# A change to a kernel

A Trainium2 kernel in raw Bass. Each change is traced through the code before it is run; then its result is given, and at the end why.

## The inputs

From the reference program:

~~~python
D_MODEL = 1024
BATCH = 1
SEQ = 256
DEPTH = 2
D_CONV_A = 512
CONV_A_WIDTH = 3
D_CONV_B = 512
CONV_B_WIDTH = 31
N_HEADS = 16
HEAD_DIM = 64
D_ATTN = N_HEADS * HEAD_DIM
BLOCK_Q = 128
N_GROUPS = 4
EXPERTS_PER_GROUP = 8
N_EXPERTS = N_GROUPS * EXPERTS_PER_GROUP
TOP_K = 2
D_EXPERT = 512
ROW_CHUNK = 256
LN_EPS = 1e-5
DEEPNORM_ALPHA = (2 * DEPTH) ** 0.25
DEEPNORM_BETA = (8 * DEPTH) ** -0.25
N_EVEN = (DEPTH + 1) // 2
N_ODD = DEPTH // 2
D_IN_EVEN = 3 * D_CONV_A + 2 * D_CONV_B
D_MIX_EVEN = D_CONV_A + D_CONV_B
RMS_EPS = 1e-6
ROPE_THETA = 500000.0
SSD_HEAD_DIM = 64
SSD_D_INNER = D_MODEL
SSD_HEADS = SSD_D_INNER // SSD_HEAD_DIM
SSD_GROUPS = 4
SSD_D_STATE = 128
SSD_CONV = 4
SSD_CHUNK = 256
SSD_CONV_DIM = SSD_D_INNER + 2 * SSD_GROUPS * SSD_D_STATE
DIL_PAIRS = ((128, 1), (512, 4), (2048, 16))
DIL_HEAD_DIM = 64
DIL_HEADS_PER_GROUP = 8
DIL_HEADS = DIL_HEADS_PER_GROUP * len(DIL_PAIRS)
DIL_QKV = DIL_HEADS * DIL_HEAD_DIM
MOBA_HEAD_DIM = 64
def setup_inputs(seed=0):
    out = dict(first_inputs(seed))
    for name, value in second_inputs(seed + 1).items():
        if name != "x":
            out[name + "_2"] = value
    return out
def setup_inputs(seed=0):
    import zlib
    import numpy as np
    out = dict(_drawn_inputs(seed))
    spreads = {}
    factors = {'even_conv_b_bias': 3.97,
     'even_norm_b_b': 7.411,
     'router_group_b': 8.0,
     'router_expert_b': 6.291,
     'even_conv_b_2': 6.188,
     'even_q_norm_2': 8.0,
     'even_k_norm_2': 8.0,
     'odd_norm_w_2': 5.751,
     'odd_q_norm_2': 8.0,
     'odd_k_norm_2': 8.0}
    for name, (base, spread) in spreads.items():
        noise = np.random.default_rng([zlib.crc32(name.encode()), seed]).standard_normal(out[name].shape)
        drawn = base * np.exp(spread * noise) if base else spread * noise
        out[name] = jnp.asarray(drawn.astype(out[name].dtype))
    for name, factor in factors.items():
        out[name] = (out[name] * factor).astype(out[name].dtype)
    return out
~~~

## The kernel

This version passes the check below. Parts that the changes do not touch are left out, as marked.

~~~python
from contextlib import ExitStack
import numpy as np
import concourse.bass as bass
from concourse import mybir
F32 = mybir.dt.float32
I32 = mybir.dt.int32
ALU = mybir.AluOpType
ACT = mybir.ActivationFunctionType
AX = mybir.AxisListType.X
P = 128
TOK = 256
D = 1024
KT = D // P
# ... lines 14 to 17 left out
QUAD = 4
QUADS = EXPERTS // QUAD
# ... lines 20 to 25 left out
QUAD_CHUNKS = 3 * QUAD
# ... lines 27 to 49 left out
CONV, MOE0, STICK, MOE1, SSD, MOBA = range(6)
# ... lines 51 to 55 left out
    at, out = 0, {}
# ... lines 57 to 77 left out
def constants(c):
    r = np.arange(P)
    row, col = r[:, None], r[None, :]
    def put(name, value, at=0):
# ... lines 82 to 84 left out
    put("ident", row == col)
# ... lines 86 to 113 left out
def build(nc, a, out, first=0, last=5):
    on = range(first, last + 1)
    turns = [n for n in TURNS if int({"x": n[1:], "h": n[1:], "q": "4" if n in
             ("qk0", "qk1", "qk2") else "5"}[n[0]]) in on]
    turn = {n: k for k, n in enumerate(turns)}
    base, at = {}, 0
# ... lines 120 to 122 left out
    in_ring = [g for g in range(at) if not any(g - base[n] in EXTRA for n in (MOE0, MOE1)
# ... lines 124 to 129 left out
    place_of, loads_of, before_in = {}, {}, {}
    held, loaded = {}, [0] * RING
    for g in in_ring:
        n, from_ = seq[g], seq[g] if g < late else seq[late]
        b = (from_ + (n - from_) % LATE_RING) % RING
# ... lines 135 to 142 stand in the diff
    ctx = ExitStack()
    with ctx:
        def sb(name, words, dt=F32):
            return ctx.enter_context(nc.sbuf_tensor(name, [P, words], dt))
        sems = {}
        def sem(name):
            if name not in sems:
                sems[name] = ctx.enter_context(nc.semaphore(name))
            return sems[name]
# ... lines 152 to 158 left out
        ps = ctx.enter_context(nc.psum_tensor("ps", [P, 8, 512], F32))
        def bank(b):
            return ps[:, b, :]
        def C(name):
            return con[:, CONST[name][0]:CONST[name][1]]
        class Region:
            def __init__(self, at=0, whole=None, size=ARENA):
                self.at, self.whole, self.size = at, arena if whole is None else whole, size
# ... lines 167 to 171 left out
        ident, ones = C("ident"), C("ones")
        x = x_w[:, :].rearrange("p (t c) -> p t c", t=2)
        xT = xT_w.rearrange("p (k t) -> p k t", k=KT)
        lnr = ln_w.rearrange("p (r c) -> p r c", r=2)
# ... lines 176 to 181 left out
        mv = sm(4, "p (t s) -> p t s", t=2)
        rstd = sm(2, "p (t s) -> p t s", t=2)
# ... lines 184 to 211 left out
        moved_T = sem("moved_T")
        x_ready = [sem(f"x_ready{t}") for t in range(2)]
# ... lines 214 to 218 left out
        def wait_x(eng, stage, tiles=(0, 1)):
            for t in tiles:
# ... lines 221 to 224 left out
                else:
                    eng.wait_ge(x_ready[t], stage - first)
# ... lines 227 to 239 left out
            def run(self, ins):
                self.add(ins)
                self.settle()
        r = Region()
        cv_mixT = r(KT * TOK, "p (k t) -> p k t", k=KT)
# ... lines 245 to 357 left out
        def layer_no(stage):
            return sum(s in on for s in (MOE0, MOE1) if s <= stage)
# ... lines 360 to 375 left out
        def _(sp):
# ... lines 377 to 379 left out
            def load(g, src):
                if before_in[g] is not None:
                    sp.wait_ge(chunk_done, before_in[g] + 1)
                sp.dma_start(slots[slot(g)], src).then_inc(w_in[slot(g)], 16)
# ... lines 384 to 387 left out
            def experts(stage, layer):
# ... lines 389 to 394 left out
                for j in order:
                    if j == QUAD_CHUNKS - 1:
                        g, src = b0 + j, expert_chunk(layer, 0, j)
                        sp.wait_ge(sem("half_done"), half_no(stage, "first"))
# ... lines 399 to 417 left out
                    elif j == SPARE:
                        sp.wait_ge(sem("logits"), layer_no(stage))
# ... lines 420 to 424 left out
                src = expert_chunk(layer, 1, QUAD_CHUNKS - 1)
# ... lines 426 to 430 left out
                with sp.Fori(2, QUADS) as i:
                    for j in range(QUAD_CHUNKS):
                        b = slot(b0 + QUAD_CHUNKS + j)
                        sp.wait_ge(chunk_done, i * QUAD_CHUNKS + (b0 + j - RING + 1))
                        src = expert_chunk(layer, i, j)
# ... lines 436 to 440 left out
                        else:
                            sp.dma_start(slots[b], src).then_inc(w_in[b], 16)
# ... lines 443 to 483 left out
            sp.wait_ge(x_ready[0], len(on))
            sp.dma_start(out_v[:, 0, :], x[:, 0, :]).then_inc(sem("out_stored"), 16)
            if MOBA in on:
                sp.wait_ge(sem("x_half"), 2 * sum(n < SSD for n in on) + 1)
            else:
                sp.wait_ge(x_ready[1], len(on))
            sp.dma_start(out_v[:, 1, 0:512], x[:, 1, 0:512]).then_inc(sem("out_stored"), 16)
            sp.wait_ge(x_ready[1], len(on))
# ... lines 492 to 494 left out
        def _(pool):
            step = Steps(pool, "pool_step")
            def rotate(grp, gains):
                mul = ALU.mult
                for w in range(2):
# ... lines 500 to 520 left out
                    part = rope_words(grp)
                    for n, (a_, f) in enumerate(((x1, cos), (x2, sin), (x2, cos), (x1, sin))):
                        step.add(pool.tensor_tensor(part[:, n], a_, f, mul))
                    step.settle()
                    step.add(pool.tensor_tensor(x1, part[:, 0], part[:, 1], ALU.subtract))
                    step.add(pool.tensor_tensor(x2, part[:, 2], part[:, 3], ALU.add))
                    step.settle()
                    pool.sem_inc(sem("at_qk"), 1)
            pool.wait_ge(const_in, 32)
            for n, stage in enumerate(on):
                if stage in (CONV, STICK):
                    if n:
                        for t in range(2):
                            pool.wait_ge(x_ready[t], n)
                    for k, v in enumerate((a["ln_mix_g"], a["ln_mix_b"])):
                        pool.dma_start(lnr[:, k, :], v[stage // 2:stage // 2 + 1, :]
                                       .broadcast_to([P, D])).then_inc(ln_in, 16)
                gains = C("qk4") if stage == SSD else C("qk5")
                if stage == SSD:
                    if first < SSD:
                        pool.wait_ge(sem("late_in"), 16 * ((first == CONV) + (first < STICK) + 1))
                    rotate(0, gains)
                    rotate(1, gains)
                    rotate(2, gains)
                if stage == MOBA:
                    rotate(g_no(3), gains)
                    rotate(g_no(4), gains)
        @block.tensor
        def _(pe):
            def transposes(name, src, ready=lambda t, kk: None, tiles=(0, 1), at=range(4)):
                for b in [2 * t + kk for t in tiles for kk in range(2)]:
                    t, kk = b // 2, b % 2
                    ready(t, kk)
                    for j in range(4):
                        k = 4 * kk + j
                        ins = pe.transpose(bank(at[b])[:, j * P:(j + 1) * P],
                                           src[:, t, k * P:(k + 1) * P], ident)
                    ins.then_inc(transposed, 1)
            def wait_T(name, n=4):
                pe.wait_ge(moved_T, 4 * turn[name] + n)
            def normed(stage):
                def ready(t, kk):
                    if kk == 0 and stage != first:
                        pe.wait_ge(sem("x_half"), 2 * (stage - first - 1) + t + 1)
                    elif stage != first or kk == 0:
                        wait_x(pe, stage, (t,))
                return ready
            def channels(g, b0):
                arrive(pe, g)
                w = slot8[slot(g)]
                for m in range(4):
                    o = ps[:, b0 + m // 2, (m % 2) * TOK:(m % 2 + 1) * TOK]
                    for k in range(KT):
                        ins = pe.matmul(o, w[:, k, m * P:(m + 1) * P], xT[:, k, :],
                                        start=(k == 0), stop=(k == KT - 1))
                ins.then_inc(chunk_done, 1)
            def tokens(g, b0):
                arrive(pe, g)
                w = slot8[slot(g)]
                for t in range(2):
                    for k in range(KT):
                        ins = pe.matmul(bank(b0 + t), xT[:, k, t * P:(t + 1) * P], w[:, k, :],
                                        start=(k == 0), stop=(k == KT - 1))
                ins.then_inc(chunk_done, 1)
            def keep_warm(n):
                for _ in range(n):
                    pe.matmul(ps[:, 5, 0:TOK], ident, con[:, 0:TOK], start=True, stop=True,
                              skip_group_check=True)
            def residual(t, n):
                pe.matmul(bank(2 * t + n), C("alpha"), x[:, t, n * 512:(n + 1) * 512],
                          start=True, stop=False, skip_group_check=True)
            def output_tile(g0, n_chunks, mixT, c, t, parts=(0, 1), ks=range(4)):
                if t == 0:
                    arrive(pe, g0 + c)
                w = slot4[slot(g0 + c)]
                for n in parts:
                    for k in ks:
                        ins = pe.matmul(bank(2 * t + n), mixT[:, 4 * c + k, t * P:(t + 1) * P],
                                        w[:, k, n * 512:(n + 1) * 512],
                                        start=(c == 0 and k == 0),
                                        stop=(c == n_chunks - 1 and k == 3),
                                        skip_group_check=True)
                if t == 1 and n == 1:
                    ins.then_inc(chunk_done, 1)
                elif t == 0 and c == n_chunks - 1:
                    ins.then_inc(tile_out, 1)
                return ins
            def output(g0, n_chunks, mixT, first_chunk=0, before=lambda c, t: None):
                for c in range(first_chunk, n_chunks):
                    for t in range(2):
                        before(c, t)
                        output_tile(g0, n_chunks, mixT, c, t)
            def conv_mixers():
                g = base[CONV]
                pe.wait_ge(sem("padded"), 1)
                for _ in range(4):
                    pe.matmul(ps[:, 7, 0:TOK], xT[:, 0, 0:P], xT[:, 0, :], start=True, stop=True,
                              skip_group_check=True)
                transposes("x0", x, lambda t, kk: wait_x(pe, CONV, (t,)))
# ... lines 620 to 622 left out
                for k0, k1 in PIECES:
                    if k0:
                        pe.wait_ge(sem("piece_in" if k1 < KT else "late_in"), 16)
                    for m in range(4):
                        for k in range(k0, k1):
                            ins = pe.matmul(ps[:, m, 0:TOK], w[:, k, m * P:(m + 1) * P],
                                            xT[:, k, :], start=(k == 0), stop=(k == KT - 1),
# ... lines 630 to 645 left out
                output_tile(g + 5, 2, cv_mixT, 0, 0, parts=(0,), ks=(0, 1))
                pe.wait_ge(sem("cv_stages"), 4)
                output_tile(g + 5, 2, cv_mixT, 0, 0, parts=(0,), ks=(2, 3))
                pe.wait_ge(sem("cv_centred"), 1)
                for m in range(4):
                    ins = pe.matmul(ps[:, 7, 0:TOK], C("mean"), cv_sq[:, m, :],
                                    start=(m == 0), stop=(m == 3))
                ins.then_inc(sem("cv_summed"), 1)
# ... lines 654 to 661 stand in the diff
                    ins = pe.matmul(ps[:, 4 + 2 * which + j // 2, (j % 2) * TOK:(j % 2 + 1) * TOK],
                                    ident[0:16, r:r + 1].broadcast_to([16, P]),
                                    C("ln_ffn")[0:16, :], start=True, stop=True)
                return ins
            def moe_round(tag, rnd, chunk, arrived, peeled, place, closing=None, counted=None):
# ... lines 667 to 685 left out
                def quad(i, chunk_at, opening=False, closing=None):
                    def spin(b, n=SPINS):
                        if not opening:
                            for _ in range(n):
                                pe.matmul(ps[:, b, 0:TOK], ident, x[:, 0, 0:TOK],
                                          start=True, stop=True, skip_group_check=True)
                    def up(e):
                        if e >= 2:
                            pe.wait_ge(s("hidden_turned"), i * QUAD + (n2 * QUAD + e - 1))
                        for half in range(2):
# ... lines 696 to 702 left out
                            arrived(pe, i, j)
                            w = chunk_at(j)
                            for k in range(4):
# ... lines 706 to 716 left out
                                if opening and j == 0 and k == 1:
                                    ins.then_inc(sem("half_done"), 1)
# ... lines 719 to 723 left out
                    def turn_hidden(e):
                        pe.wait_ge(s("hidden"), i * QUAD + (n2 * QUAD + e + 1))
                        pe.transpose(ps[:, 4 + e % 2, 0:P], hid[:, e % 2, :],
                                     ident).then_inc(s("turning"), 1)
# ... lines 728 to 754 left out
                    for k in range(4):
                        arrived(pe, i, 2 * QUAD + k)
                        w = chunk_at(2 * QUAD + k)
                        for n in range(2):
# ... lines 759 to 769 left out
                            if closing and k == 3 and n == 0:
                                ins.then_inc(sem("half_done"), 1)
# ... lines 772 to 804 left out
            def experts(stage, layer):
                no, name = layer_no(stage), f"x{stage}"
                rw = C("router_w").rearrange("p (l k n) -> p l k n", l=2, k=KT)
                def router(t):
                    for k in range(KT):
                        if t == 0 and k % 4 == 0:
                            wait_T(name, 1 + k // 4)
                        elif k == 0:
                            pe.wait_ge(sem("router_fed"), no)
                        elif k == 4:
                            wait_T(name)
                        ins = pe.matmul(ps[:, 6, t * 36:(t + 1) * 36],
                                        xT[:, k, t * P:(t + 1) * P], rw[:, layer, k, :],
# ... lines 818 to 820 left out
                transposes(name, x, normed(stage), (0,))
                for t in range(2):
                    pe.matmul(ps[:, 6, t * 36:(t + 1) * 36], ones[32:33, :],
                              con[32:33, rb:rb + 36], start=(t == 0), stop=False,
                              skip_group_check=True)
                router(0)
                wait_x(pe, stage, (0,))
                residual(0, 0)
                transposes(name, x, normed(stage), (1,))
                router(1).then_inc(sem("logits"), 1)
                residual(0, 1)
                wait_x(pe, stage, (1,))
                residual(1, 0)
                residual(1, 1)
                for _ in range(FRONT_SPINS):
                    pe.matmul(ps[:, 7, 0:TOK], ident, con[:, 0:TOK], start=True, stop=True,
                              skip_group_check=True)
# ... lines 838 to 846 left out
                def arrived(eng, i, j):
                    opening = isinstance(i, int) and i == 0
                    if j == TAIL:
                        eng.wait_ge(sem("m_tail_in"), i * 16 + (16 * QUADS * layer + 16))
                    elif not opening:
                        g = b0 + QUAD_CHUNKS + j
                        eng.wait_ge(w_in[slot(g)], i * (16 * QUAD_CHUNKS // RING)
                                    + 16 * (seq[g] // RING + 1 - QUAD_CHUNKS // RING))
                    elif j in EXTRA:
                        if j == EXTRA[0]:
                            eng.wait_ge(sem("m_extra_in"), 16 * (len(EXTRA) - 1) * (layer + 1))
                        elif j == SPARE:
                            eng.wait_ge(sem("m_spare_in"), 16 * (layer + 1))
                    else:
                        arrive(eng, b0 + j)
# ... lines 862 to 866 left out
                def closing(which):
                    if which == 0 or stage != MOE0 or not turned_raw:
                        norm_rows(layer, which).then_inc(sem("ln_rows"), 1)
                moe_round("m", layer, chunk_done, arrived,
# ... lines 871 to 873 left out
                keep_warm(7 if stage == MOE0 else 9)
# ... lines 875 to 877 left out
                with nc.body(f"pe_more_{layer}", valid_engines=[pe.engine]):
                    pe.sem_inc(sem(f"m{layer}_more_chunk"), 1)
# ... lines 880 to 891 left out
            def stick_breaking():
                g = base[STICK]
                def ready(t, kk):
                    if kk:
                        pe.wait_ge(sem("norm_act"), raw_roots + 3 + t)
                    else:
                        pe.wait_ge(sem("x_half"), 2 * (STICK - first - 1) + t + 1)
                transposes("x2", x, ready if turned_raw else normed(STICK))
# ... lines 900 to 902 left out
                def quarter(c, q):
# ... lines 904 to 907 left out
                    if c < 5:
                        for k in range(KT):
                            ins = pe.matmul(ps[:, 6 + q // 2, (q % 2) * TOK:(q % 2 + 1) * TOK],
                                            w[:, k, q * P:(q + 1) * P], xT[:, k, :],
                                            start=(k == 0), stop=(k == KT - 1))
                    else:
                        t = q // 2
                        for k in range(4 * (q % 2), 4 * (q % 2) + 4):
                            ins = pe.matmul(bank(6 + t), xT[:, k, t * P:(t + 1) * P], w[:, k, :],
# ... lines 917 to 923 stand in the diff
                    elif k == 4:
                        pe.wait_ge(sem("residual_in"), (2 if CONV in on else 0) + 2 - t)
# ... lines 926 to 932 stand in the diff
                    if k == 3 and t == 1:
                        ins.then_inc(sem("half_done"), 1)
                    return ins
                def z(pr):
                    if pr:
# ... lines 938 to 948 left out
                def later(pr):
                    if pr == 0 and first < STICK:
                        pe.wait_ge(sem("late_in"), 16 * ((first == CONV) + 1))
# ... lines 952 to 983 left out
                wait_x(pe, STICK)
# ... lines 985 to 988 left out
                for t in range(2):
                    for k in range(KT):
                        ins = pe.matmul(bank(4 + t), xT[:, k, t * P:(t + 1) * P], w[:, k, :],
# ... lines 992 to 1035 left out
                mix(6)
                out(1, 4)
                later(7)
                out(0, 4)
                out(0, 5)
                out(0, 6)
# ... lines 1042 to 1048 stand in the diff
            def half(kind, g, part, b, ks=range(KT)):
                if part == 0 and ks[0] == 0:
                    if b in holder:
                        pe.wait_ge(sem("at_proj"), holder[b])
                    projected[0] += 1
                    holder[b] = projected[0]
                    arrive(pe, g)
                w = slot8[slot(g)]
                if kind == "gate":
                    ms = (2 * part, 2 * part + 1)
                    if len(ks) < KT:
                        ms = ms[0:1] if ks[0] == 0 else ms[1:]
                    for m in ms:
                        for k in range(KT):
                            ins = pe.matmul(ps[:, b + part, (m % 2) * TOK:(m % 2 + 1) * TOK],
                                            w[:, k, m * P:(m + 1) * P], xT[:, k, :],
                                            start=(k == 0), stop=(k == KT - 1))
                else:
                    for k in ks:
                        ins = pe.matmul(bank(b + part), xT[:, k, part * P:(part + 1) * P],
                                        w[:, k, :], start=(k == 0), stop=(k == KT - 1))
                if part == 1 and ks[-1] == KT - 1:
                    ins.then_inc(chunk_done, 1)
            def seven(g, n):
# ... lines 1073 to 1089 left out
                x1, x2 = xT[:, :, 0:P], xT[:, :, P:TOK]
# ... lines 1091 to 1113 left out
            def attention(grp, ahead, extra=None, opening=False, fills=None, turned=None):
                taken_up = projected[0]
                def ready(t, kk):
# ... lines 1117 to 1120 left out
                parts = [(g, n) for kind, g in ahead if kind != "gate" for n in range(7)]
                begun = []
# ... lines 1123 to 1200 left out
            def ssd_dilated():
                g = base[SSD]
                def ready(t, kk):
                    pe.wait_ge(sem(f"h_ready{t}"), kk + 1)
# ... lines 1205 to 1212 left out
                if first < SSD:
                    pe.wait_ge(sem("late_in"), 16 * ((first == CONV) + (first < STICK) + 1))
# ... lines 1215 to 1295 left out
                parts = [(g + 6 + c, n) for c in range(3) for n in range(7)]
# ... lines 1297 to 1332 left out
            def block_attention():
                g = base[MOBA]
                def ready(t, kk):
                    pe.wait_ge(sem(f"h_ready{t}"), (2 if SSD in on else 0) + kk + 1)
# ... lines 1337 to 1373 left out
                output_tile(g + 8, 2, mixT12, 1, 1, parts=(0,)).then_inc(tile_out, 1)
# ... lines 1375 to 1382 left out
        def _(act):
# ... lines 1384 to 1389 left out
            def move_T(name, dst, scale=1.0, banks=None, order=range(4), moved=moved_T,
                       at=range(4)):
                for b in banks or (0, 1):
                    act.wait_ge(transposed, 4 * turn[name] + order.index(b) + 1)
                    kk = b % 2
                    act.activation(dst[:, 4 * kk:4 * kk + 4, (b // 2) * P:(b // 2 + 1) * P],
                                   bank(at[b]).rearrange("p (k c) -> p k c", k=4), ACT.Copy,
                                   scale=scale).then_inc(moved, 1)
# ... lines 1398 to 1407 left out
            def conv_mixers():
                g = base[CONV]
                move_T("x0", xT, banks=(0, 2))
                for c in range(2):
                    done(g + c)
                    src = bank(6).rearrange("p (m t) -> p m t", m=2) if c else ps[:, 0:2, 0:TOK]
# ... lines 1414 to 1424 left out
                act.activation(cv_a.rearrange("p (b m) t -> p b (m t)", b=2), two_banks(4),
                               ACT.Copy).then_inc(sem("cv_act_out"), 1)
                taps = C("conv_a").rearrange("p (m k) -> p m k", m=4)
                act.wait_ge(sem("cv_stages"), 1)
                for m in range(4):
                    act.activation(cv_y[:, m, :], cv_apad[:, m, 0:TOK], ACT.Copy,
# ... lines 1431 to 1435 left out
                for m in range(4):
                    act.activation(cv_mixT[:, 4 + m, :], cv_g[:, m, :], ACT.Silu,
# ... lines 1438 to 1441 left out
                if MOE0 not in on:
                    root(1, 1)
            def moe_round(tag, rnd, chunk, first_chunk):
# ... lines 1445 to 1449 left out
                def move_xg(count, ks=slice(4, 8), words=slice(0, 512)):
                    act.wait_ge(s("gathered"), count)
                    act.activation(xg[:, ks, :],
                                   ps[:, 7, words].rearrange("p (k s) -> p k s", s=P),
                                   ACT.Copy).then_inc(s("xg_high"), 1)
# ... lines 1455 to 1458 left out
                def quad(i, closing=False):
                    def move_hidden(e):
                        act.wait_ge(s("turning"), i * QUAD + (n2 * QUAD + e + 1))
                        act.activation(hidT[:, e, :], ps[:, 4 + e % 2, 0:P],
                                       ACT.Copy).then_inc(s("hidden_turned"), 1)
# ... lines 1464 to 1470 left out
                    act.activation(back, ps[:, 4, 0:TOK], ACT.Copy).then_inc(s("back_moved"), 1)
# ... lines 1472 to 1474 left out
                    if closing:
                        act.wait_ge(sem("ln_rows"), 2 * rnd + 1)
                        act.activation(lnr[:, 0, :].rearrange("p (n c) -> p n c", n=2),
                                       two_banks(4), ACT.Copy).then_inc(sem("ln_gain_moved"), 1)
                        act.wait_ge(sem("half_done"), half_no((MOE0, MOE1)[rnd], "last"))
                    else:
                        act.wait_ge(chunk, i * QUAD_CHUNKS + (first_chunk + QUAD_CHUNKS))
                    act.activation(yg[:, 0:512], bank(6), ACT.Copy).then_inc(s("yg_moved"), 1)
                with act.Fori(0, QUADS - 1 if main else QUADS) as i:
                    quad(i)
                if main:
                    quad(QUADS - 1, closing=True)
            def experts(stage, layer):
# ... lines 1488 to 1496 stand in the diff
                act.activation(dexp[:, :, 0], gap, ACT.Exp).then_inc(sem("exp_out"), 1)
                silu_table()
                moe_round("m", layer, chunk_done, base[stage])
                act.wait_ge(sem("m_counted"), layer + 1)
                n = act.value_load(cnt_i[0:1, :], min_val=0, max_val=TOK)
# ... lines 1502 to 1509 left out
            def stick_breaking():
                g = base[STICK]
                if turned_raw:
                    for t in range(2):
                        roots[0] += 1
                        act.wait_ge(sem("norm_dve"), roots[0])
                        act.activation(x[:, t, 512:], bank(2 * t + 1), ACT.Identity,
                                       bias=shift[:, t, 0:1], scale=rstd[:, t, 0:1])\
                            .then_inc(sem("norm_act"), 1)
                    cols = C("ffn_cols")
                    for b in (0, 2):
                        act.wait_ge(transposed, 4 * turn["x2"] + b + 1)
                        for k in range(4):
                            ins = act.activation(
                                xT[:, k, (b // 2) * P:(b // 2 + 1) * P],
                                bank(b)[:, k * P:(k + 1) * P], ACT.Identity,
                                bias=cols[:, KT + k:KT + k + 1], scale=cols[:, k:k + 1])
                        ins.then_inc(moved_T, 1)
                else:
                    move_T("x2", xT)
                def take(c):
# ... lines 1531 to 1533 left out
                    if kind == 2:
                        ins = act.activation(sk_v[:, :, half * 512:(half + 1) * 512],
                                             two_banks(b), ACT.Copy)
                    else:
                        m = KT * kind + 4 * half
                        ins = act.activation(
                            sk_qk[:, m:m + 4].rearrange("p (b m) t -> p b (m t)", b=2),
                            two_banks(b), ACT.Copy, scale=1.0 if kind else 0.125)
# ... lines 1542 to 1660 left out
            def spread(grp):
                act.activation(at_wx[grp % 2].rearrange("p t (h d) -> p (t h) d", d=64),
                               at_wt[:, grp].rearrange("p t h -> p (t h)").unsqueeze(2)
                               .broadcast_to([P, 16, 64]), ACT.Copy).then_inc(sem("at_wx"), 1)
            def rms(stage):
                for t in range(2):
                    wait_x(act, stage, (t,))
                    act.activation(junk[:, t, :], x[:, t, :], ACT.Square,
                                   accum_out=mv[:, t, 0:1]).then_inc(sem("h_sq"), 1)
                    root(1, 2 + t)
            def move_scaled(name, column, moved=moved_T):
                act.wait_ge(transposed, 4 * turn[name] + 2)
# ... lines 1673 to 1675 left out
                ins.then_inc(moved, 1)
            def ssd_dilated():
                g = base[SSD]
                rms(SSD)
                if first < SSD:
                    act.wait_ge(sem("late_in"), 16 * ((first == CONV) + (first < STICK) + 1))
# ... lines 1682 to 1689 left out
                for c in range(4):
# ... lines 1691 to 1693 left out
                    for m in range(4):
                        src = ps[:, 4 + 2 * (c % 2) + m // 2, (m % 2) * TOK:(m % 2 + 1) * TOK]
# ... lines 1696 to 1794 left out
        def _(dve):
            step = Steps(dve, "dve_step")
            mul, add, sub, eq = ALU.mult, ALU.add, ALU.subtract, ALU.is_equal
# ... lines 1798 to 1800 left out
            def move_T(name, dst, banks=(2, 3), column=None, order=range(4), at=range(4),
                       gain=None):
                for b in banks:
                    kk = b % 2
                    dve.wait_ge(transposed, 4 * turn[name] + order.index(b) + 1)
                    o = dst[:, 4 * kk:4 * kk + 4, (b // 2) * P:(b // 2 + 1) * P]
                    i = bank(at[b]).rearrange("p (k c) -> p k c", k=4)
                    if gain is not None:
                        ins = dve.tensor_scalar(o, i, gain, 0.125, mul, mul)
                    elif column is None:
                        ins = dve.tensor_copy(o, i)
                    else:
                        f = column[:, 4 * kk:4 * kk + 4].unsqueeze(2).broadcast_to([P, 4, P])
                        ins = dve.tensor_tensor(o, i, f, mul)
                    ins.then_inc(moved_T, 1)
# ... lines 1816 to 1827 left out
            def root_end(o, n, at=0):
                v, y, w = root_parts(o, at)
                dve.wait_ge(sem("norm_act"), n)
                if o.shape[1] == 1:
                    step.run(dve.scalar_tensor_tensor(w, v, y, y, mul, mul))
                    step.run(dve.tensor_scalar(o, w, 1.5, y, add, mul))
                    return
                step.run(dve.tensor_tensor(w, v, y, mul))
                step.run(dve.tensor_tensor(w, w, y, mul))
                step.run(dve.scalar_tensor_tensor(o, w, 1.5, y, add, mul))
            def inv_root(o, i, scale, eps):
                root_end(o, root_begin(o, i, scale, eps))
            def add_residual(stage, t, b):
                dve.wait_ge(sem("half_done"), half_no(stage, "out"))
                dve.scalar_tensor_tensor(two_banks(b), x[:, t].rearrange("p (n c) -> p n c", n=2),
                                         float(ALPHA), two_banks(b), mul, add)\
                    .then_inc(sem("residual_in"), 1)
            def half_statistics(at, t, n):
                step.add(dve.bn_stats(stats[:, t, n, :], bank(at[t] + n)))
            def layer_norm(stage, before_last=lambda: None):
                mixer = stage in (CONV, STICK)
                begun = {}
                at = STICK_OUT if stage == STICK else (0, 2)
                def arrived(t):
                    if stage in (MOE0, MOE1):
                        dve.wait_ge(sem("m_scattered"), SCATTERS * layer_no(stage) - 1 + t)
                    elif t == 0:
                        dve.wait_ge(tile_out, out_no(stage))
# ... lines 1856 to 1863 stand in the diff
                def centred(t):
                    if mixer:
                        dve.wait_ge(ln_in, 32 * sum(n in (CONV, STICK) for n in on if n <= stage))
                    else:
                        dve.wait_ge(sem("ln_gain_moved"), layer_no(stage))
                    gain = lnr[:, 0, :].rearrange("p (n c) -> p n c", n=2)
                    step.add(dve.scalar_tensor_tensor(
                        x[:, t].rearrange("p (n c) -> p n c", n=2), two_banks(at[t]),
                        mv[:, t, 0:1], gain, sub, mul))
                def scaled(t):
                    root_end(rstd[:, t], begun[t], t)
                    if t:
                        before_last()
                    if not mixer:
                        dve.wait_ge(sem("ln_rows"), 2 * layer_no(stage))
                    for n in range(2):
                        part = x[:, t, n * 512:(n + 1) * 512]
                        bias = lnr[:, 1, n * 512:(n + 1) * 512] if mixer else bank(6 + n)
                        ins = dve.scalar_tensor_tensor(part, part, rstd[:, t, 0:1], bias, mul,
                                                       add)
                        ins.then_inc(x_ready[t] if n else sem("x_half"), 1)
                arrived(0)
                statistics(0)
                if stage == MOE0 and turned_raw:
                    arrived(1)
                    statistics(1)
                    for t in range(2):
                        root_end(rstd[:, t], begun[t], t)
                        roots[0] += 1
                        dve.scalar_tensor_tensor(shift[:, t], mv[:, t, 0:1], -1.0, rstd[:, t], mul,
                                                 mul).then_inc(sem("norm_dve"), 1)
                        dve.tensor_scalar(x[:, t, 0:512], bank(2 * t), mv[:, t, 0:1],
                                          rstd[:, t, 0:1], sub, mul).then_inc(sem("x_half"), 1)
                    return
                centred(0)
                if stage in (MOE0, MOE1):
# ... lines 1900 to 1911 stand in the diff
                        if k:
                            step.settle_but(len(tiles) - 1)
                            ins = dve.scalar_tensor_tensor(
                                dst[:, m, :], src[:, m, k:k + TOK], w[:, m * n + k:m * n + k + 1],
                                dst[:, m, :], mul, add)
                        elif bias is not None:
                            ins = dve.tensor_scalar(dst[:, m, :], src[:, m, 0:TOK],
                                                    w[:, m * n:m * n + 1], bias[:, m:m + 1],
                                                    mul, add)
                        else:
                            ins = dve.tensor_scalar(dst[:, m, :], src[:, m, 0:TOK],
                                                    w[:, m * n:m * n + 1], None, mul)
                        step.add(ins)
            def conv_mixers():
                g = base[CONV]
                dve.memset(xT[:, 0, :], 0.0).then_inc(sem("padded"), 1)
                step.add(dve.memset(cv_gpad[:, :, 0:CONV_B - 1], 0.0))
                step.add(dve.memset(cv_apad[:, :, 0:CONV_A - 1], 0.0))
                move_T("x0", xT, banks=(1, 3))
                sig = cv_sig.rearrange("p (m t) -> p m t", m=4)
                def gated(c):
                    dve.wait_ge(chunk_done, g + c + 1)
                    dve.wait_ge(sem("cv_act_out"), c + 1)
                    src = bank(7).rearrange("p (m t) -> p m t", m=2) if c else ps[:, 2:4, 0:TOK]
                    dve.tensor_tensor(cv_gpad[:, 2 * c:2 * c + 2, CONV_B - 1:], src,
# ... lines 1937 to 1945 left out
                taps(cv_gpad, cv_g, C("conv_b"), CONV_B, range(1, TAPS_APART), tiles=(2, 3))
# ... lines 1947 to 1954 left out
                dve.sem_inc(sem("cv_stages"), 1)
# ... lines 1956 to 1959 left out
                for b in range(2):
                    m = slice(2 * b, 2 * b + 2)
                    dve.tensor_tensor(cv_mixT[:, m, :],
                                      bank(4 + b).rearrange("p (m t) -> p m t", m=2),
# ... lines 1964 to 1966 left out
                step.run(dve.tensor_tensor(
                    cv_g, cv_g, ps[:, 6:7, 0:TOK].broadcast_to([P, 4, TOK]), sub))
# ... lines 1969 to 1975 left out
                add_residual(CONV, 1, 2)
                layer_norm(CONV)
# ... lines 1978 to 1982 left out
            def moe_round(tag, rnd, chunk, first_chunk, weigh=None):
# ... lines 1984 to 2001 left out
                def quad(i, closing=False):
# ... lines 2003 to 2018 left out
                    else:
                        dve.wait_ge(s("scattered"), SCATTERS * (rnd + 1) - 3)
                        half_statistics((0, 2), 0, 0)
                    dve.wait_ge(chunk, i * QUAD_CHUNKS + (first_chunk + QUAD_CHUNKS))
                    dve.tensor_copy(yg[:, 512:], bank(7)).then_inc(s("yg_moved"), 1)
                    if closing:
                        dve.wait_ge(s("scattered"), SCATTERS * (rnd + 1) - 2)
                        half_statistics((0, 2), 1, 0)
                        step.settle()
                with dve.Fori(0, QUADS - 1 if main else QUADS) as i:
                    quad(i)
                if main:
                    quad(QUADS - 1, closing=True)
# ... lines 2032 to 2038 stand in the diff
                four, rv4 = [P, 2, 4, 8], C("rev4").unsqueeze(1).broadcast_to([P, 2, 4])
                rv8 = C("rev8").unsqueeze(1).unsqueeze(1).broadcast_to(four)
                el = lg[:, :, 4:36].rearrange("p t (g j) -> p t g j", g=4)
                tie, one, lower, second = eights
                of_group = g1h.unsqueeze(3).broadcast_to(four)
# ... lines 2044 to 2048 left out
                dve.tensor_tensor(ge_m, lg[:, :, 0:4], gm.broadcast_to([P, 2, 4]), sub)\
# ... lines 2050 to 2078 left out
                step.run(dve.tensor_tensor(apart, best[:, 1], best[:, 0], sub))
# ... lines 2080 to 2129 left out
            def stick_breaking():
                g = base[STICK]
                if turned_raw:
                    cols = C("ffn_cols")
                    for b in (1, 3):
                        dve.wait_ge(transposed, 4 * turn["x2"] + b + 1)
# ... lines 2136 to 2140 left out
                        ins.then_inc(moved_T, 1)
                    dve.wait_ge(sem("ln_gain_moved"), layer_no(MOE0))
                    dve.wait_ge(sem("ln_rows"), 2 * layer_no(MOE0))
                    for t in range(2):
                        step.add(dve.tensor_tensor(x[:, t], x[:, t], lnr[:, 0, :], mul))
                    for t in range(2):
                        step.settle_but(1 - t)
                        dve.tensor_tensor(x[:, t].rearrange("p (n c) -> p n c", n=2),
                                          x[:, t].rearrange("p (n c) -> p n c", n=2),
                                          two_banks(6), add).then_inc(x_ready[t], 1)
# ... lines 2151 to 2185 left out
                if first < STICK:
                    dve.wait_ge(sem("late_in"), 16 * ((first == CONV) + 1))
# ... lines 2188 to 2223 left out
            def x_sums(name):
# ... lines 2225 to 2227 left out
                if name == "h5":
                    dve.wait_ge(sem("h5_moved"), 1)
                    dve.wait_ge(moved_T, 4 * turn[name] + 3)
                    dve.sem_inc(moved_T, 1)
                else:
                    dve.wait_ge(moved_T, 4 * turn[name] + 4)
# ... lines 2234 to 2240 left out
            summed = [0]
            def w_sums(upto):
                for n in range(summed[0], min(upto, 4 * len(sevens))):
# ... lines 2244 to 2260 left out
                    dve.tensor_tensor(w_sum[n % W_SUMS], a_, b_, sub).then_inc(sem("w_sums"), 1)
# ... lines 2262 to 2284 left out
            def attention(grp, out_g, mask, g_ahead=None, between=lambda pr: None,
                          last=lambda: None, turned=lambda: None):
# ... lines 2287 to 2376 left out
            def ssd_dilated():
# ... lines 2378 to 2383 left out
                if first < SSD:
                    dve.wait_ge(sem("late_in"), 16 * ((first == CONV) + (first < STICK) + 1))
# ... lines 2386 to 2486 left out
                dve.sem_inc(sem("norm_dve"), 1)
                dve.sem_inc(sem("ss_y"), 1)
                roots[0] += 1
                ss_rooted = roots[0]
                def between(pr):
# ... lines 2492 to 2497 left out
                    elif pr:
# ... lines 2499 to 2503 left out
                        if pr == 4:
                            step.settle()
                            dve.sem_inc(sem("ss_y"), 1)
# ... lines 2507 to 2536 left out
                def normed(t):
                    rms_begin(2, t)
                    rms_norm(2, t)
                finish(SSD, normed if MOBA in on else lambda t: None)
            def finish(stage, after=lambda t: None):
                for t in range(2):
                    if t == 0:
                        dve.wait_ge(tile_out, out_no(stage))
                    elif stage == MOBA:
                        dve.wait_ge(tile_out, out_no(stage) + 1)
                        dve.tensor_tensor(x[:, t, 0:512], bank(2 * t), x[:, t, 0:512], add)\
                            .then_inc(sem("x_half"), 1)
                        dve.wait_ge(chunk_done, base[stage] + STAGE_CHUNKS[stage])
                        dve.tensor_tensor(x[:, t, 512:], bank(2 * t + 1), x[:, t, 512:], add)\
                            .then_inc(x_ready[t], 1)
# ... lines 2552 to 2555 left out
                    dve.tensor_tensor(xt, two_banks(2 * t), xt, add).then_inc(x_ready[t], 1)
# ... lines 2557 to 2609 left out
            if first != CONV:
                wait_x(dve, first)
# ... lines 2612 to 2616 left out
def stream(w_in, columns, w_out):
    halves = [c if isinstance(c, tuple) else (c, c + 256) for c in columns]
# ... lines 2619 to 2622 left out
def streams(a):
# ... lines 2624 to 2627 left out
    last = down[:, :, 3].reshape(2, QUADS, P, QUAD, 2, 512).transpose(0, 1, 2, 4, 3, 5)
# ... lines 2629 to 2692 left out
~~~

## The check

Each version is built for the chip and then run in the instruction-level simulator with its race detector on. The run must end, and the outputs must be finite and agree with the reference within bounds. A version can fail by a data race, a semaphore race, a deadlock, NaN or inf, wrong values, a read of memory that it has not written, or a refusal by the build. The simulator fills memory that was never written with NaN and refuses most reads of bytes that still belong to an earlier tile.

## Change 1, to the kernel above

~~~diff
--- before.py
+++ after.py
@@ -135,8 +135,10 @@
         loaded[b] += 1
         place_of[g], loads_of[g], before_in[g] = b, loaded[b], held.get(b)
         held[b] = g
-    halves = [(n, what) for n, what in ((CONV, "out"), (MOE0, "first"), (MOE0, "last"),
-                                        (STICK, "out"), (MOE1, "first"), (MOE1, "last"))
+    halves = [(n, what) for n, what in ((CONV, "out"), (CONV, "summed"),
+                                        (MOE0, "first"), (MOE0, "last"),
+                                        (STICK, "out"), (STICK, "summed"),
+                                        (MOE1, "first"), (MOE1, "last"))
               if n in on]
     def half_no(stage, what):
         return halves.index((stage, what)) + 1
@@ -654,8 +656,11 @@
                 output_tile(g + 5, 2, cv_mixT, 0, 0, parts=(1,)).then_inc(sem("half_done"), 1)
                 output_tile(g + 5, 2, cv_mixT, 0, 1)
                 pe.wait_ge(sem("cv_mixed"), 4)
-                output(g + 5, 2, cv_mixT, 1,
-                       lambda c, t: pe.wait_ge(sem("residual_in"), t + 1))
+                pe.wait_ge(sem("residual_in"), 1)
+                output_tile(g + 5, 2, cv_mixT, 1, 0)
+                pe.wait_ge(sem("residual_in"), 2)
+                output_tile(g + 5, 2, cv_mixT, 1, 1, parts=(0,)).then_inc(sem("half_done"), 1)
+                output_tile(g + 5, 2, cv_mixT, 1, 1, parts=(1,))
             def norm_rows(layer, which):
                 for j in range(4):
                     r = 8 * layer + 4 * which + j
@@ -917,7 +922,7 @@
                                             start=(k == 0), stop=(k == KT - 1))
                     if q == 3:
                         ins.then_inc(chunk_done, 1)
-                def out(t, k):
+                def out(t, k, parts=(0, 1)):
                     c = k // 4
                     if k == 0:
                         pe.wait_ge(sem("sk_taken"), 6 if t == 0 else 3)
@@ -926,7 +931,7 @@
                     arrive(pe, g + 6 + c)
                     pe.wait_ge(sem("sk_oT"), k + 1)
                     w = slot4[slot(g + 6 + c)]
-                    for n in range(2):
+                    for n in parts:
                         ins = pe.matmul(bank(STICK_OUT[t] + n), sk_mixT[:, k, t * P:(t + 1) * P],
                                         w[:, k % 4, n * 512:(n + 1) * 512], start=(k == 0),
                                         stop=(k == KT - 1), skip_group_check=True)
@@ -1042,7 +1047,10 @@
                 mix(7)
                 out(0, 7).then_inc(tile_out, 1)
                 for k in (5, 6, 7):
-                    ins = out(1, k)
+                    ins = out(1, k, (0,))
+                ins.then_inc(sem("half_done"), 1)
+                for k in (5, 6, 7):
+                    ins = out(1, k, (1,))
                 ins.then_inc(chunk_done, 1)
             projected = [0]
             holder = {}
@@ -1488,9 +1496,12 @@
                 move_T(f"x{stage}", xT, banks=(0, 1))
                 if stage != first:
                     root(1, 1)
-                move_T(f"x{stage}", xT, banks=(2,), moved=sem("router_fed"))
-                act.wait_ge(sem("router_fed"), layer_no(stage))
-                act.sem_inc(moved_T, 1)
+                name = f"x{stage}"
+                move_T(name, xT, banks=(2,), moved=sem("router_fed"))
+                act.wait_ge(transposed, 4 * turn[name] + 4)
+                act.activation(xT[:, 6:8, P:TOK],
+                               bank(3)[:, TOK:].rearrange("p (k c) -> p k c", k=2),
+                               ACT.Copy).then_inc(moved_T, 1)
                 act.wait_ge(sem("exp_arg"), 2 * layer_no(stage) - 1)
                 act.activation(ge, ge_m, ACT.Exp).then_inc(sem("exp_out"), 1)
                 act.wait_ge(sem("exp_arg"), 2 * layer_no(stage))
@@ -1856,8 +1867,14 @@
                     else:
                         dve.wait_ge(chunk_done, base[stage] + STAGE_CHUNKS[stage])
                 def statistics(t):
-                    for n in range(2) if mixer else (1,):
-                        half_statistics(at, t, n)
+                    if mixer and t:
+                        dve.wait_ge(sem("half_done"), half_no(stage, "summed"))
+                        half_statistics(at, t, 0)
+                        arrived(t)
+                        half_statistics(at, t, 1)
+                    else:
+                        for n in range(2) if mixer else (1,):
+                            half_statistics(at, t, n)
                     step.settle()
                     step.run(dve.bn_aggr(mv[:, t, :], stats[:, t].rearrange("p n s -> p (n s)")))
                     begun[t] = root_begin(rstd[:, t], mv[:, t, 1:2], 1.0, LN_EPS, t)
@@ -1900,12 +1917,21 @@
                     arrived(1)
                     statistics(1)
                     scaled(0)
+                    centred(1)
+                    scaled(1)
                 else:
                     scaled(0)
-                    arrived(1)
                     statistics(1)
-                centred(1)
-                scaled(1)
+                    for n in range(2):
+                        part = x[:, 1, n * 512:(n + 1) * 512]
+                        step.run(dve.scalar_tensor_tensor(
+                            part, bank(at[1] + n), mv[:, 1, 0:1],
+                            lnr[:, 0, n * 512:(n + 1) * 512], sub, mul))
+                        if n == 0:
+                            root_end(rstd[:, 1], begun[1], 1)
+                        dve.scalar_tensor_tensor(part, part, rstd[:, 1, 0:1],
+                                                 lnr[:, 1, n * 512:(n + 1) * 512], mul, add)\
+                            .then_inc(x_ready[1] if n else sem("x_half"), 1)
             def taps(src, dst, w, n, which, bias=None, tiles=range(4)):
                 for k in which:
                     for m in tiles:
@@ -2032,7 +2058,10 @@
             def experts(stage, layer):
                 no = layer_no(stage)
                 dve.memset(rankm[:, :, 32:], 0.0).then_inc(sem("padded"), 1)
-                move_T(f"x{stage}", xT, banks=(3,))
+                dve.wait_ge(transposed, 4 * turn[f"x{stage}"] + 4)
+                dve.tensor_copy(xT[:, 4:6, P:TOK],
+                                bank(3)[:, 0:TOK].rearrange("p (k c) -> p k c", k=2))\
+                    .then_inc(moved_T, 1)
                 dve.wait_ge(sem("padded"), no + (first == CONV))
                 dve.wait_ge(sem("logits"), no)
                 lg = ps[:, 6, 0:72].rearrange("p (t n) -> p t n", t=2)
~~~

### Trace

1. The hunks, in order.
- H1: `halves` gains `(CONV, "summed")` and `(STICK, "summed")`; semaphore `half_done`.
- H2: PE, CONV chunk 1 unrolled; tile 1 part 0 (bank 2) increments `half_done`.
- H3, H4: `out(t, k, parts)` on PE; banks `STICK_OUT[t] + n`.
- H5: STICK tile 1, k = 5, 6, 7 runs part 0, then `half_done`, then part 1, then `chunk_done`.
- H6: ACT `experts`: the `router_fed` wait and `sem_inc(moved_T, 1)` go; new read of `bank(3)[:, TOK:]` into `xT[:, 6:8, P:TOK]`, incrementing `moved_T`.
- H7: DVE `statistics(1)` for mixers waits on `half_done`, reads bank `at[1]`, then `arrived(1)`, then bank `at[1] + 1`.
- H8: DVE mixer tile 1 normalised half by half; `x`, `lnr`, `rstd`, `x_half`, `x_ready[1]`.
- H9: DVE `experts` copies `bank(3)[:, 0:TOK]` into `xT[:, 4:6, P:TOK]`, incrementing `moved_T`.

2. H1, numbering with all stages on. The new list gives CONV out 1, CONV summed 2, MOE0 first 3, MOE0 last 4, STICK out 5, STICK summed 6, MOE1 first 7, MOE1 last 8. The increments all sit on PE matmuls: chunk 0 part 1 of tile 0 (1), the new H2 one (2), `opening and j == 0 and k == 1` (3), `closing and k == 3 and n == 0` (4), `k == 3 and t == 1` (5), the new H5 one (6), then 7 and 8. Does a printed wait use a stale constant? SP, ACT and `add_residual` all call `half_no(...)`, so they shift with the list. The Trainium skill, "TensorE: Matmul & The Clock Gate", states that matmuls start and end in program order, so each count names one matmul.

3. H2. The removed `output(g + 5, 2, cv_mixT, 1, ...)` ran c = 1, t = 0 after `residual_in >= 1` and t = 1 after `residual_in >= 2`; both waits are kept. Can one matmul get two increments? `output_tile(..., 1, 0)` takes the `elif` and increments `tile_out`. `output_tile(..., 1, 1, parts=(0,))` ends with n = 0, so `t == 1 and n == 1` fails and `t == 0` fails; only `half_done` is attached. `parts=(1,)` ends with n = 1 and increments `chunk_done` once. Part 0 has `stop` at c = 1, k = 3, so bank 2 is whole at count 2.

4. H3 to H5. For k = 5, 6, 7, `k % 4` is 1, 2, 3 and c = 1. `out(1, k, (0,))` writes bank `STICK_OUT[1]`, with `stop` at k = 7; the second loop writes bank `STICK_OUT[1] + 1`. None has `start`, since `start=(k == 0)`. The inner `k == 3 and t == 1` increment does not fire. `arrive` and `pe.wait_ge(sem("sk_oT"), k + 1)` now run twice per k; the repeated `sk_oT` wait is already met. The body of `arrive` is left out. `chunk_done` still comes once, on the last matmul.

5. H7. For CONV, at = (0, 2). `half_statistics(at, 1, 0)` reads bank 2 after `half_done >= 2`, while PE may write bank 3. A bank conflict? The banks differ, and no printed PE access to bank 2 comes before the transposes gated by `x_half`. `arrived(1)` waits on `chunk_done >= base + STAGE_CHUNKS` before `bn_stats` on bank 3, which replaces the `arrived(1)` removed in H8. For STICK the same holds at count 6. MoE stages take the `else` branch as before.

6. H8. The waits inside the dropped `centred(1)` and `scaled(1)`: `ln_in` was already waited in `centred(0)` on DVE; `ln_rows` applies only to non-mixers; `before_last()` no longer runs for mixers. `layer_norm(CONV)` passes none; the call for STICK is left out. n = 0: `step.run` writes `x[:, 1, 0:512]` and settles, `root_end` writes `rstd[:, 1]` through `step.run`, then the scale reads both and increments `x_half`. n = 1: `step.run` writes `x[:, 1, 512:]`, the scale increments `x_ready[1]`. `mv[:, 1]` comes from `step.run(bn_aggr)`. Each op has at most one PSUM tensor input. One increment each of `x_half` and `x_ready[1]` per tile, as before.

7. H8 against PE. `x_half` for tile 1 now fires before DVE reads bank 3 at n = 1. PE's `normed` lets b = 2 (t = 1, kk = 0) transpose into bank 2 after `x_half`; DVE's reads of bank 2 were settled before that increment. b = 3 writes bank 3 only after `wait_x(pe, stage, (1,))`, that is `x_ready[1]`, which follows the settled read of bank 3. For CONV this closes. For STICK the value of `STICK_OUT` is left out, so its banks against the transposes and bank 6 cannot be set down.

8. H6 and H9, counts for MOE0 with T = `turn["x1"]`. Before: ACT gave `moved_T` two increments for banks 0 and 1, one by `sem_inc`, and DVE one for bank 3: four. After: ACT two, ACT one for `xT[:, 6:8]`, DVE one for `xT[:, 4:6]`: four. PE waits for 4T+1 and 4T+2 for tile 0. Could a bank 3 increment meet those? Both need `transposed >= 4T+4`, which PE gives in `transposes(..., (1,))`, issued after `router(0)` passed both waits. `wait_T(name)` at 4T+4 needs both new halves. `xT[:, 0:4, P:TOK]` is covered by `pe.wait_ge(sem("router_fed"), no)`, and ACT's new increment comes behind that copy on its queue. Shapes: bank 3 columns j*128 hold k = 4 + j; `0:TOK` gives k = 4, 5 and `TOK:` gives k = 6, 7, each [128, 2, 128]. The data mapping is right, and the writes to `xT` are disjoint.

9. H6 and H9, PSUM. PE's fourth transpose group increments `transposed` to 4T+4. ACT: `act.wait_ge(transposed, 4 * turn[name] + 4)`, then reads `bank(3)[:, TOK:]` on all 128 partitions. DVE: `dve.wait_ge(transposed, 4 * turn[f"x{stage}"] + 4)`, then reads `bank(3)[:, 0:TOK]` on all 128 partitions. Does anything order the two reads? Before its read ACT waits only on `transposed` and, in `root`, on DVE's earlier root work. DVE's preceding instruction is the `rankm` memset; its last printed wait on ACT is `norm_act` in `root_end`, which precedes ACT's copies. Neither waits on `moved_T`. The same increment releases both engines into bank 3, all four quadrants. The Trainium skill, "PSUM — Partial Sum Buffer", states that two engines on one bank and quadrant at once raise `PSUM_COLLISION`, a ScalarE read with a VectorE read included and with disjoint columns too, and that guarding goes by bank, not address. The old code had bank 3 read by DVE alone. The pair is unordered on every schedule, first at MOE0, again at MOE1.

10. Weighing. Counts, shapes and operands close in steps 2 to 8; the repeated `arrive`, `before_last` and `STICK_OUT` rest on unprinted lines. The STICK ones come after MOE0. The printed fault is the unordered ACT and DVE reads of bank 3 in step 9, met in MOE0's front. The uncertain part is whether a read against a read is reported as a bank conflict by the detector; the check lists PSUM bank conflicts under data races. The forecast is failure by a data race on bank 3.

Verdict before the run: it fails with a data race (chance of passing: 27 in 100).

### Result

The version failed with a data race.

~~~text
PsumBankConflict: PSUM bank conflict (core 0): Activation READ(ps) and the earlier DVE READ(ps) both use PSUM bank 3, partitions 0-31, and nothing orders them: the earlier instruction is DVE instruction #170 and engine Activation is only synchronized with DVE instructions through #168.
Prior Instruction I-7322 : DVE TensorCopy wait:S[transposed]>=8 out=[dt.float32@spare_set+1152:[[4096, 128], [256, 2], [1, 128]]] in=[dt.float32@ps_set+1536:[[4096, 128], [1, 256]]]  update:S[moved_T]++1
Current Instruction I-5865 : ACT Activation wait:S[transposed]>=8 out=[dt.float32@spare_set+1664:[[4096, 128], [256, 2], [1, 128]]] in=[dt.float32@ps_set+1792:[[4096, 128], [1, 256]], 0, 1, 0] func=ActivationFunctionType.Copy  update:S[moved_T]++1
~~~

## Trying a fix

Step 9 of the trace found this fault. The message's ACT Activation from `ps_set+1792` and DVE TensorCopy from `ps_set+1536` are the two halves of bank 3, both released by `transposed` >= 8. A repair must order ACT behind DVE's copy, whose increment makes `moved_T` 4T+3.

~~~diff
--- before.py
+++ after.py
@@ -1500,4 +1500,5 @@
                 move_T(name, xT, banks=(2,), moved=sem("router_fed"))
                 act.wait_ge(transposed, 4 * turn[name] + 4)
+                act.wait_ge(moved_T, 4 * turn[name] + 3)
                 act.activation(xT[:, 6:8, P:TOK],
                                bank(3)[:, TOK:].rearrange("p (k c) -> p k c", k=2),
~~~

ACT gives `moved_T` its first two increments of the turn itself, so 4T+3 can be reached only with DVE's copy complete; ACT then adds the fourth. DVE's copy waits on PE alone, and `root(1, 1)` lies before the new wait, so no cycle appears. PE's `wait_T(name)` still needs both reads before bank 3 is written again. Both MoE stages share the line. The remaining risk is STICK's unprinted banks and a later fault that the first one hid. Chance of passing: 82 in 100.

The patched version passed the check.

The run confirms that waiting for `moved_T` at 4T+3 puts ACT's read behind DVE's; nothing was run on a chip. The patch cures the fault, since two engines' reads of one bank and quadrant need an order. The try said that a repair must put ACT behind DVE's copy; the reverse order, or leaving bank 3 to one engine, would also remove this fault. It keeps the division of bank 3 but gives up the overlap of its two copies. `experts` serves MOE0 and MOE1, so one line covers both. No run tested the half-by-half hunks alone.

## Why change 1 failed

The Trainium skill, "PSUM — Partial Sum Buffer", states the rule: two engines on one bank and quadrant at once collide, read against read and disjoint columns included. On a chip the harm comes when the reads overlap: the same page reports `PSUM_COLLISION` and mostly wrong data for colliding readers. Before the change, DVE's `move_T(f"x{stage}", xT, banks=(3,))` kept ACT out of this bank.

The trace in hindsight. The forecast was right, and step 9 decided it. Two side remarks are false, and the verdict rests on neither. Step 9 says that DVE's `norm_act` wait precedes ACT's copies, but in `experts` ACT's `root(1, 1)` stands after `move_T(f"x{stage}", xT, banks=(0, 1))`, so that wait precedes only the copies of banks 2 and 3. Step 10 says that the check lists PSUM bank conflicts under data races; the check as printed lists a data race without mention of PSUM banks, and it is the result that files the `PsumBankConflict` under it.

The result settles step 10's doubt: the detector reports a read against a read on one bank. Steps 4, 6 and 7 left the repeated `arrive`, `before_last` and `STICK_OUT` open on left-out lines; the patched version keeps those hunks unchanged and passes, so they raise no fault in the simulator. Step 9's claim that nothing else orders ACT behind DVE rested partly on the unprinted body of `root`; the message confirms it.

To carry over. When two engines among TensorE, ScalarE and VectorE use PSUM, reads as well as writes, check that the two accesses fall in different banks or quadrants, or that one is ordered after the other's completion. Disjoint columns and a shared wait on the producer do not separate them.
